# A change to a kernel

A Trainium2 kernel in Tile for eight cores. Each change is traced through the code before it is run; then its result is given, and at the end why.

## The inputs

From the reference program:

~~~python
D_MODEL = 1024
BATCH = 1
SEQ = 256
DEPTH = 2
CTX_LEN = 256
GRID_W = 64
BLOCK = 128
HEAD_DIM = 64
ROPE_THETA = 10000.0
EPS = 1e-6
ML_HEADS = 4
ML_DIM = 128
ML_WIDTH = ML_HEADS * ML_DIM
WIN_Q_HEADS = 8
WIN_KV_HEADS = 2
WINDOW = 128
WIN_WIDTH = WIN_Q_HEADS * HEAD_DIM
WIN_KV_WIDTH = WIN_KV_HEADS * HEAD_DIM
GLB_Q_HEADS = 8
GLB_KV_HEADS = 2
GLB_WIDTH = GLB_Q_HEADS * HEAD_DIM
GLB_KV_WIDTH = GLB_KV_HEADS * HEAD_DIM
N_BRANCH = 3
BRANCH_WIDTH = 512
D_FF = ((8 * D_MODEL + 3 * 256 - 1) // (3 * 256)) * 256
SPLITS = (ML_WIDTH, ML_WIDTH, ML_WIDTH, ML_WIDTH, 2 * ML_HEADS, 2 * ML_HEADS,
          WIN_WIDTH, WIN_KV_WIDTH, WIN_KV_WIDTH,
          GLB_WIDTH, GLB_KV_WIDTH, GLB_KV_WIDTH,
          N_BRANCH * D_MODEL)
D_IN = sum(SPLITS)
ML_F_OFF = 4 * ML_WIDTH + 2 * ML_HEADS
kernel_name = 'hybrid_mlstm_swa_axial_gqa_dit'
_drawn_inputs = setup_float32
def setup_float32(seed: int = 0) -> dict:
    key = jax.random.key(0)
    ks = jax.random.split(key, 24)
    f32 = jnp.float32
    def lin(k, shape, fan_in):
        return jax.random.normal(k, shape, f32) * fan_in ** -0.5
    def gain(k, shape):
        return 1.0 + 0.05 * jax.random.normal(k, shape, f32)
    b_in = 0.02 * jax.random.normal(ks[8], (DEPTH, D_IN), f32)
    f_bias = 3.0 + 3.0 * jax.random.uniform(ks[9], (DEPTH, 2 * ML_HEADS), f32)
    b_in = b_in.at[:, ML_F_OFF:ML_F_OFF + 2 * ML_HEADS].set(f_bias)
    return {
        'x': jax.random.normal(ks[0], (BATCH, SEQ, D_MODEL), f32),
        'c': jax.random.normal(ks[1], (BATCH, D_MODEL), f32),
        'ctx': jax.random.normal(ks[2], (BATCH, CTX_LEN, D_MODEL), f32),
        'c_ctx': jax.random.normal(ks[3], (D_MODEL,), f32),
        'w_mod': lin(ks[4], (DEPTH, D_MODEL, 6 * D_MODEL), D_MODEL),
        'b_mod': 0.02 * jax.random.normal(ks[5], (DEPTH, 6 * D_MODEL), f32),
        'norm1_g': gain(ks[6], (DEPTH, D_MODEL)),
        'w_in': lin(ks[7], (DEPTH, D_MODEL, D_IN), D_MODEL),
        'b_in': b_in,
        'ml_norm_g': gain(ks[10], (DEPTH, ML_HEADS, ML_DIM)),
        'win_sink': jax.random.normal(ks[11], (DEPTH, WIN_Q_HEADS), f32),
        'qn_g': gain(ks[12], (DEPTH, HEAD_DIM)),
        'kn_g': gain(ks[13], (DEPTH, HEAD_DIM)),
        'w_br': lin(ks[14], (DEPTH, N_BRANCH, BRANCH_WIDTH, D_MODEL), BRANCH_WIDTH),
        'w_o': lin(ks[15], (DEPTH, D_MODEL, D_MODEL), D_MODEL),
        'norm2_g': gain(ks[16], (DEPTH, D_MODEL)),
        'w_ff1': lin(ks[17], (DEPTH, D_MODEL, D_FF), D_MODEL),
        'w_ff3': lin(ks[18], (DEPTH, D_MODEL, D_FF), D_MODEL),
        'w_ff2': lin(ks[19], (DEPTH, D_FF, D_MODEL), D_FF),
        'final_g': gain(ks[20], (D_MODEL,)),
    }
def setup_float32(seed=0):
    import zlib
    import numpy as np
    out = dict(_drawn_inputs(seed))
    spreads = {}
    factors = {'ml_norm_g': 4.197, 'win_sink': 8.0, 'qn_g': 8.0, 'kn_g': 8.0}
    for name, (base, spread) in spreads.items():
        noise = np.random.default_rng([zlib.crc32(name.encode()), seed]).standard_normal(out[name].shape)
        drawn = base * np.exp(spread * noise) if base else spread * noise
        out[name] = jnp.asarray(drawn.astype(out[name].dtype))
    for name, factor in factors.items():
        out[name] = (out[name] * factor).astype(out[name].dtype)
    return out
def setup_inputs():
    return {k: jnp.asarray(v).astype(jnp.bfloat16) for k, v in setup_float32(0).items()}
~~~

## The kernel

This version passes the check below. Parts that the changes do not touch are left out, as marked.

~~~python
import numpy as np
import concourse.bass as bass
import concourse.tile as tile
from concourse import mybir
from concourse.kernels.custom_comms.mesh import (
    tile_mesh_allgather_device,
    tile_mesh_alltoall_device,
)
F32 = mybir.dt.float32
F16 = mybir.dt.float16
BF = mybir.dt.bfloat16
AF = mybir.ActivationFunctionType
OP = mybir.AluOpType
AX = mybir.AxisListType
GROUPS = [list(range(8))]
ALL = ("core_a", "core_b", "hbm")
EPS = 1e-6
NEG = -1.0e30
ST = 272
CQ, CWQ, CK, CWK, CV, CWV, CIF, CO, CG, CW = 0, 128, 272, 400, 544, 672, 800, 816, 944, 1328
FT = [(0, 128), (128, 128), (256, 96)]
def input_shard_spec():
# ... lines 23 to 35 left out
def _tables():
# ... lines 37 to 41 left out
    rope = np.concatenate([np.tile(np.cos(ang), (2, 1)), np.tile(np.sin(ang), (2, 1))], axis=1)
# ... lines 43 to 66 left out
    cf = np.concatenate([i128, i128[::-1], tri, tri.T, ones], axis=1).astype(np.float32)
    return c16, cb, cm, cf, rope.astype(np.float32)
def kernel(tc, ins, outs):
    nc = tc.nc
    with tc.manual_schedule(engines={mybir.EngineType.Activation}):
        _body(tc, nc, ins, outs)
def _body(tc, nc, ins, outs):
    V, S, G, T, SY = nc.vector, nc.scalar, nc.gpsimd, nc.tensor, nc.sync
    from contextlib import ExitStack
    import ml_dtypes
    bfa = ml_dtypes.bfloat16
    c16_np, cb_np, cm_np, cf_np, rope_np = _tables()
    with ExitStack() as es:
        wp = es.enter_context(tc.sbuf_pool(name="wp", bufs=1))
        cp = es.enter_context(tc.sbuf_pool(name="cp", bufs=1))
        ap = es.enter_context(tc.sbuf_pool(name="ap", bufs=2))
        a1 = es.enter_context(tc.sbuf_pool(name="a1", bufs=1))
        pm = es.enter_context(tc.psum_pool(name="pm", bufs=4))
        pa = es.enter_context(tc.psum_pool(name="pa", bufs=4))
        def act(out, in_, func, bias=None, scale=None, **kw):
            a = {}
            if bias is not None:
                a["bias"] = bias
            if scale is not None:
                a["scale"] = scale
            return S.activation(out, in_, func, **a, **kw)
        LNEXP, TANH = "natural_log_exp_and_others", "silu_and_others"
        S.preload_act_table_set(LNEXP)
        pid = SY.partition_id()
        pidv = V.partition_id()
        hd = pid // 2
        gd = pid // 4
        xo = ap.tile([64, 1024], BF, name="xo", tag="a2ar")
        SY.dma_start(out=xo[0:32, :], in_=ins["ctx"].rearrange("o t d -> (o t) d"))
        SY.dma_start(out=xo[32:64, :], in_=ins["x"].rearrange("o t d -> (o t) d"))
        t_cb = cp.tile([128, 640], BF, name="t_cb")
        S.dma_start(out=t_cb[:], in_=nc.inline_tensor(cb_np.astype(bfa), name="cb")[:])
        crow = cp.tile([2, 128], BF, name="crow")
        S.dma_start(out=crow[0:1, :], in_=ins["c_ctx"].rearrange("(o k) -> o k", o=1))
        S.dma_start(out=crow[1:2, :], in_=ins["c"][:, :])
        t_c16 = cp.tile([128, 384], F16, name="t_c16")
        S.dma_start(out=t_c16[:], in_=nc.inline_tensor(c16_np, name="c16")[:])
        wmod = []
        for l in range(2):
            w = wp.tile([128, 6144], BF, name=f"wmod{l}", tag="wmod")
            wmod.append(w)
        SY.dma_start(out=wmod[0][:, 0:2048], in_=ins["w_mod"][0][:, 0:2048])
        t_cf = cp.tile([128, 640], F32, name="t_cf")
        G.dma_start(out=t_cf[:], in_=nc.inline_tensor(cf_np, name="cf")[:])
        rows = cp.tile([64, 128], BF, name="rows")
        G.memset(rows[:], 1.0)
        G.dma_start(out=rows[0:16, :], in_=ins["norm1_g"].rearrange("l (f p) -> (l f) p", p=128))
        brow = cp.tile([96, 128], BF, name="brow")
        G.dma_start(out=brow[:], in_=ins["b_mod"].rearrange("l (f p) -> (l f) p", p=128))
        binr = a1.tile([2, 3600], BF, name="binr", tag="yall1")
        G.dma_start(out=binr[:], in_=ins["b_in"][:, 0:3600])
        bing = a1.tile([2, 3072], BF, name="bing", tag="yall0")
        G.dma_start(out=bing[:], in_=ins["b_in"][:, 3600:6672])
        G.dma_start(out=rows[16:32, :], in_=ins["norm2_g"].rearrange("l (f p) -> (l f) p", p=128))
        G.dma_start(out=rows[32:40, :], in_=ins["final_g"].rearrange("(f p) -> f p", p=128))
        G.dma_start(out=rows[40:42, 64:128], in_=ins["qn_g"][:, :])
        G.dma_start(out=rows[42:44, 64:128], in_=ins["kn_g"][:, :])
        SY.dma_start(out=rows[44:46, :], in_=ins["ml_norm_g"][:, bass.ds(hd, 1), :].rearrange("l o e -> (l o) e"))
        snkb = cp.tile([128, 2], BF, name="snkb")
        G.dma_start(out=snkb[:], in_=ins["win_sink"].rearrange("l h -> (l h)").partition_broadcast(128))
        t_rope = cp.tile([128, 512], F32, name="t_rope")
        G.dma_start(out=t_rope[:], in_=nc.inline_tensor(rope_np, name="crope")[:])
        t_mask = cp.tile([128, 4, 256], BF, name="t_mask")
        G.dma_start(out=t_mask[:].rearrange("p a b -> p (a b)"), in_=nc.inline_tensor(cm_np.astype(bfa), name="cmask")[:])
# ... lines 136 to 138 left out
        win, wbr, wo, wf1, wf3, wf2 = [], [], [], [], [], []
        def load_win(l):
            w = wp.tile([128, 8, CW], BF, name=f"win{l}", tag="win")
            src = ins["w_in"][l].rearrange("(k p) n -> p k n", p=128)
            def pair(dst, base, off):
                for i in range(2):
                    SY.dma_start(out=w[:, :, dst + 64 * i:dst + 64 * i + 64], in_=src[:, :, bass.ds(off + base + 768 * i, 64)])
            def one(dst, off):
                SY.dma_start(out=w[:, :, dst:dst + 128], in_=src[:, :, bass.ds(off, 128)])
            SY.dma_start(out=w[:, :, CIF:CIF + 16], in_=src[:, :, 2048:2064])
            one(CV, hd * 128 + 1024)
            pair(CWV, 2704, gd * 64)
            pair(CWK, 2576, gd * 64)
            one(CK, hd * 128 + 512)
            pair(CWQ, 2064, pid * 64)
            one(CQ, hd * 128)
            one(CO, hd * 128 + 1536)
            for i in range(3):
                one(CG + 128 * i, pid * 128 + 3600 + 1024 * i)
            win.append(w)
        def load_rest(l):
            b = wp.tile([128, 12, 128], BF, name=f"wbr{l}")
            SY.dma_start(out=b[:, 0:4, :], in_=ins["w_br"][l, 0].rearrange("(k p) n -> p k n", p=128))
            SY.dma_start(out=b[0:64, 4:12, :], in_=ins["w_br"][l, 1].rearrange("(k p) n -> p k n", p=64))
            SY.dma_start(out=b[64:128, 4:12, :], in_=ins["w_br"][l, 2].rearrange("(k p) n -> p k n", p=64))
            wbr.append(b)
            o = wp.tile([128, 1024], BF, name=f"wo{l}")
            SY.dma_start(out=o[:], in_=ins["w_o"][l])
            wo.append(o)
            f1 = wp.tile([128, 8, 352], BF, name=f"wf1{l}", tag="wf1")
            SY.dma_start(out=f1[:], in_=ins["w_ff1"][l].rearrange("(k p) n -> p k n", p=128))
            wf1.append(f1)
            f3 = wp.tile([128, 8, 352], BF, name=f"wf3{l}", tag="wf3")
            SY.dma_start(out=f3[:], in_=ins["w_ff3"][l].rearrange("(k p) n -> p k n", p=128))
            wf3.append(f3)
            f2 = wp.tile([128, 3, 1024], BF, name=f"wf2{l}", tag="wf2")
            SY.dma_start(out=f2[:, 0:2, :], in_=ins["w_ff2"][l][0:256].rearrange("(k p) n -> p k n", p=128))
            SY.dma_start(out=f2[0:96, 2, :], in_=ins["w_ff2"][l][256:352])
            wf2.append(f2)
        load_win(0)
        SY.dma_start(out=wmod[0][:, 2048:6144], in_=ins["w_mod"][0][:, 2048:6144])
        load_rest(0)
        SY.dma_start(out=wmod[1][:], in_=ins["w_mod"][1])
        load_win(1)
        load_rest(1)
        epsb = cp.tile([128, 1], F32, name="epsb")
        V.memset(epsb[:], EPS)
        mhalf = cp.tile([128, 1], F32, name="mhalf")
        G.memset(mhalf[:], -0.5)
        oneb = cp.tile([128, 1], F32, name="oneb")
        V.memset(oneb[:], 1.0)
        crp = pa.tile([128, 2], BF, name="crp", tag="pa")
        T.transpose(crp[:], crow[:], idbf[0:2, 0:2])
        ce = cp.tile([128, 2], F32, name="ce")
        act(ce[:], crp[:], AF.Exp, scale=-1.0)
        ce1 = cp.tile([128, 2], F32, name="ce1")
        V.tensor_scalar(ce1[:], ce[:], 1.0, None, OP.add)
        ce2 = cp.tile([128, 2], F32, name="ce2")
        V.reciprocal(ce2[:], ce1[:])
        cs = cp.tile([128, 2], F16, name="cs")
        V.tensor_tensor(cs[:], ce2[:], crp[:], OP.mult)
        junk = ap.tile([64, 1024], BF, name="junk", tag="mW")
        ss0 = cp.tile([64, 1], F32, name="ss0")
        act(junk[:], xo[:], AF.Square, scale=1.0 / 32, accum_out=ss0[:])
        lg0 = cp.tile([64, 1], F32, name="lg0")
        act(lg0[:], ss0[:], AF.Ln, bias=epsb[0:64])
        rs0 = cp.tile([64, 1], F32, name="rs0")
        act(rs0[:], lg0[:], AF.Exp, scale=-0.5)
        xn = ap.tile([64, 1024], F16, name="xn", tag="a2as")
        V.tensor_scalar(xn[:], xo[:], rs0[:], None, OP.mult)
        xnp = pa.tile([128, 8, 64], F16, name="xnp", tag="pa")
        for f in range(8):
            T.transpose(xnp[:, f, :], xn[:, 128 * f:128 * f + 128], id16[0:64, 0:64])
        xg = {}
        for s in (0, 1):
            xm = ap.tile([128, 256], F16, name="hmine", tag=f"hmine{s}")
            V.tensor_copy(xm[:].rearrange("p (f t) -> p f t", f=8), xnp[:, :, 32 * s:32 * s + 32])
            x_ = cp.tile([128, 8, 8, 32], F16, name=f"xg{s}", tag=f"hT{s}")
# ... lines 217 to 219 left out
        mods = []
        for l in range(2):
            mods.append(dict(md=cp.tile([128, 2, 48], F32, name=f"mod{l}"),
                             A=cp.tile([128, 2, 2, 8], F32, name=f"modA{l}"),
                             hg=cp.tile([128, 2, 8], F32, name=f"modhg{l}")))
        def modulation(l, t0, t1):
            n = t1 - t0
            ps = pa.tile([128, n, 2], F32, name="modps", tag="pa")
            for t in range(t0, t1):
                T.matmul(ps[:, t - t0, :], wmod[l][:, 128 * t:128 * t + 128], cs[:], start=True, stop=True)
            mine = cp.tile([128, 2 * n], F32, name=f"modmine{l}{t0}")
            V.tensor_copy(mine[:], ps[:].rearrange("p t s -> p (t s)"))
            al = cp.tile([128, 8, 2 * n], F32, name=f"modall{l}{t0}")
            tile_mesh_allgather_device(tc, al[:], mine[:], "R p f -> S p R f", replica_groups=GROUPS, stream="m")
            sm = cp.tile([128, n, 2], F32, name=f"modsum{l}{t0}")
            V.tensor_reduce(sm[:].rearrange("p t s -> p (t s)"), al[:].rearrange("p r f -> p f r"), AX.X, OP.add)
            m = mods[l]
            for s in range(2):
                V.tensor_tensor(m["md"][:, s, t0:t1], sm[:, :, s], bmod[:, l, t0:t1], OP.add)
            for i, (k, gof) in enumerate(((1, 8 * l), (4, 16 + 8 * l))):
                if t0 <= 8 * k and 8 * k + 8 <= t1:
                    for s in range(2):
                        V.scalar_tensor_tensor(m["A"][:, i, s, :], m["md"][:, s, 8 * k:8 * k + 8], 1.0, vec[:, gof:gof + 8], OP.add, OP.mult)
            if t0 <= 16 and 24 <= t1:
                V.tensor_scalar(m["hg"][:], m["md"][:, :, 16:24], 0.5, None, OP.mult)
        vp = pa.tile([128, 256], BF, name="vp", tag="pa")
        T.transpose(vp[:, 0:64], rows[:], idbf[0:64, 0:64])
        T.transpose(vp[:, 128:224], brow[:], idbf[0:96, 0:96])
        vec = cp.tile([128, 64], F32, name="vec")
        V.tensor_copy(vec[:], vp[:, 0:64])
        bmod = cp.tile([128, 2, 48], F32, name="bmod")
        V.tensor_copy(bmod[:].rearrange("p a b -> p (a b)"), vp[:, 128:224])
        modulation(0, 0, 16)
        pk = cp.tile([2, CW], BF, name="pk")
        hv, gv_ = (pidv // 2) * 128, (pidv // 4) * 64
        def bcopy(dst, off, n):
            V.tensor_copy(pk[:, dst:dst + n], binr[:, off if isinstance(off, slice) else bass.ds(off, n)])
        V.tensor_copy(pk[:, CIF:CIF + 16], binr[:, 2048:2064])
        for dst, base in ((CV, 1024), (CK, 512), (CQ, 0), (CO, 1536)):
            bcopy(dst, hv + base, 128)
        for i in range(2):
            bcopy(CWV + 64 * i, gv_ + 2704 + 768 * i, 64)
            bcopy(CWK + 64 * i, gv_ + 2576 + 768 * i, 64)
            bcopy(CWQ + 64 * i, pidv * 64 + 2064 + 768 * i, 64)
        for i in range(3):
            V.tensor_copy(pk[:, CG + 128 * i:CG + 128 * i + 128], bing[:, bass.ds(pidv * 128 + 1024 * i, 128)])
        bp = pa.tile([128, 8, 2], BF, name="bp", tag="pa")
        for i, col in enumerate((CQ, CK, CO, CWQ, CWK, CG, CG + 128, CG + 256)):
            T.transpose(bp[:, i, :], pk[:, col:col + 128], idbf[0:2, 0:2])
        bcol = cp.tile([128, 8, 2], F32, name="bcol")
        V.tensor_copy(bcol[:], bp[:])
        gbh = cp.tile([128, 3, 2], F32, name="gbh")
        V.tensor_scalar(gbh[:], bcol[:, 5:8, :], 0.5, None, OP.mult)
        nob = cp.tile([128, 2], F32, name="nob")
        V.tensor_scalar(nob[:], bcol[:, 2, :], -1.0, None, OP.mult)
        onel = cp.tile([2, 2, 128], BF, name="onel")
        for l in range(2):
            V.tensor_copy(onel[:, l, :], idbf[0:2, l:l + 1].to_broadcast([2, 128]))
        qg = cp.tile([128, 2], F32, name="qg")
        V.tensor_scalar(qg[:], vec[:, 40:42], 0.125, None, OP.mult)
        kg = vec[:, 42:44]
        snk = cp.tile([128, 2], F32, name="snk")
        V.tensor_copy(snk[:], snkb[:])
        mown = cp.tile([128, 2, 2, 128], BF, name="mown")
        V.tensor_copy(mown[:].rearrange("p j d q -> p (j d) q"), t_mask[:, :, bass.ds((pidv % 2) * 128, 128)])
        lnb = cp.tile([128, 1], F32, name="lnb")
        V.memset(lnb[0:64, :], 1.0)
        V.memset(lnb[64:128, :], EPS)
        srow = cp.tile([1, 128], F16, name="srow")
# ... lines 289 to 291 left out
        for l in range(2):
            for i, g in enumerate((qg, kg)):
                c_ = cp.tile([128, 256], F32, name=f"cosg{l}{i}")
                G.tensor_scalar(c_[:], t_rope[:, 0:256], g[:, l:l + 1], None, OP.mult)
                r_ = cp.tile([128, 128], F16, name=f"rotg{l}{i}")
                G.tensor_scalar(r_[:], rot16, g[:, l:l + 1], None, OP.mult)
                cosg[l, i], rotg[l, i] = c_, r_
        Lt = cp.tile([34, 4, 128], F32, name="Lt")
        G.memset(Lt[:], 0.0)
        G.memset(Lt[32:34], 1.0)
        Rt = cp.tile([34, 2, 2, 128], F32, name="Rt")
        G.memset(Rt[:], 0.0)
        nsel = cp.tile([2, 2], F32, name="nsel")
# ... lines 305 to 308 left out
        csel = cp.tile([34, 1], F32, name="csel")
        V.memset(csel[:], 0.0)
        V.memset(csel[32:34], 1.0)
        zr = cp.tile([2, 512], F32, name="zr")
        G.memset(zr[:], 0.0)
        az = cp.tile([128, 4, 4], F32, name="az")
        V.memset(az[:], 0.0)
        V1 = cp.tile([128, 4, 132], F16, name="V1")
        V.memset(V1[:, :, 128:132], 1.0)
        Vt = cp.tile([128, 4, 2, 128], F16, name="Vt")
# ... lines 319 to 322 left out
        xrp = pa.tile([128, 8, 64], BF, name="xrp", tag="pa")
        for f in range(8):
            T.transpose(xrp[:, f, :], xo[:, 128 * f:128 * f + 128], idbf[0:64, 0:64])
        for s in (0, 1):
            xr = cp.tile([128, 8, 32], F32, name=f"xres{s}")
            V.tensor_copy(xr[:], xrp[:, :, 32 * s:32 * s + 32])
            xres[s] = xr
        for s in (0, 1):
            h = cp.tile([128, 8, 256], F16, name=f"hC{s}", tag=f"hC{s}")
            md, A = mods[0]["md"], mods[0]["A"]
            for f in range(8):
                V.tensor_scalar(h[:, f, :].rearrange("p (r t) -> p r t", t=32), xg[s][:, :, f, :],
                                A[:, 0, s, f:f + 1], md[:, s, f:f + 1], OP.mult, OP.add)
            hT[s] = h
        def norm_local(s, l, which, fin=False):
            xr = xres[s]
            sq = ap.tile([128, 8, 32], BF, name="nsq")
            V.tensor_tensor(sq[:], xr[:], xr[:], OP.mult)
            ps = pa.tile([32, 8], F32, name="nps", tag="pa")
            for f in range(8):
                T.matmul(ps[:, 0:1], sq[:, f, :], onesbf[:, 0:1], start=(f == 0), stop=(f == 7))
            vc = ap.tile([32, 1], F32, name="nvc")
            V.tensor_scalar(vc[:], ps[:, 0:1], 1.0 / 1024, EPS, OP.mult, OP.add)
            rc = ap.tile([32, 1], F32, name="nrc")
            G.tensor_tensor(rc[:], vc[:], mhalf[0:32], OP.pow)
            dg = ap.tile([32, 32], F32, name="ndg")
            V.tensor_scalar(dg[:], idf[0:32, 0:32], rc[:], None, OP.mult)
            rs = pa.tile([128, 32], F32, name="nrs", tag="pa")
            T.matmul(rs[:], onesf[0:32, :], dg[:], start=True, stop=True)
            gain = vec[:, 32:40] if fin else mods[l]["A"][:, which, s, :]
            xa = ap.tile([128, 8, 32], F32, name="nxa")
            G.tensor_tensor(xa[:], xr[:], gain.unsqueeze(2).to_broadcast([128, 8, 32]), OP.mult)
            rb = rs[:].unsqueeze(1).to_broadcast([128, 8, 32])
            if fin:
                o = ap.tile([128, 8, 32], BF, name="nfo")
                V.tensor_tensor(o[:], xa[:], rb, OP.mult)
                return o
            t1 = ap.tile([128, 8, 32], F32, name="nt1")
            V.tensor_tensor(t1[:], xa[:], rb, OP.mult)
            hm = ap.tile([128, 256], F16, name="hmine", tag=f"hmine{s}")
            V.tensor_tensor(hm[:].rearrange("p (f t) -> p f t", f=8), t1[:],
                            mods[l]["md"][:, s, 24 * which:24 * which + 8].unsqueeze(2).to_broadcast([128, 8, 32]), OP.add)
            h = cp.tile([128, 8, 8, 32], F16, name=f"hT{s}n", tag=f"hT{s}")
            tile_mesh_allgather_device(tc, h[:].rearrange("p r f t -> p r (f t)"), hm[:], "R p f -> S p R f",
                                       replica_groups=GROUPS, stream=f"s{s}")
            hT[s] = h
            if which == 0:
                hc = cp.tile([128, 8, 256], F16, name=f"hC{s}n", tag=f"hC{s}")
                for i, e in enumerate((V, G)):
                    f0, f1 = ((0, 5), (5, 8))[i]
                    e.tensor_copy(hc[:, f0:f1, :].rearrange("p f (r t) -> p f r t", t=32),
                                  h[:, :, f0:f1, :].rearrange("p r f t -> p f r t"))
                hT[s] = hc
        def reduce_residual(s, send, gate):
            rc = ap.tile([128, 8, 256], BF, name="a2ar")
            tile_mesh_alltoall_device(tc, rc[:], send[:], replica_groups=GROUPS, stream=f"s{s}")
            ps = pa.tile([128, 256], F32, name="rps", tag="pa")
            for r in range(8):
                T.matmul(ps[:], idbf, rc[:, r, :], start=(r == 0), stop=(r == 7))
            t = ap.tile([128, 8, 32], F32, name="rt")
            V.tensor_tensor(t[:], ps[:].rearrange("p (f t) -> p f t", f=8), gate.unsqueeze(2).to_broadcast([128, 8, 32]), OP.mult)
            V.tensor_tensor(xres[s][:], xres[s][:], t[:], OP.add)
        def layer(l):
# ... lines 386 to 388 left out
            def proj(col, s, n=128):
                ps = pm.tile([128, 256], F32, name="proj", tag="pm")
                for k in range(8):
                    T.matmul(ps[:], w[:, k, col:col + n], hT[s][:, k, :], start=(k == 0), stop=(k == 7))
                return ps
            ifg = a1.tile([128, 4, 4], F32, name="ifg")
            for ch in range(4):
                s, b = ch // 2, ch % 2
                ps = pm.tile([128, 272], F32, name="vps", tag="pm")
# ... lines 398 to 405 left out
            t0 = a1.tile([128, 4, 2], F32, name="lf0")
            V.scalar_tensor_tensor(t0[:], fx, -1.0, fx, OP.mult, OP.max)
            t1 = a1.tile([128, 4, 2], F32, name="lf1")
            act(t1[:], t0[:], AF.Exp, scale=-1.0)
            t2 = a1.tile([128, 4, 2], F32, name="lf2")
            act(t2[:], t1[:], AF.Ln, bias=oneb[:])
            lf = a1.tile([128, 2, 2, 2], F32, name="lf")
# ... lines 413 to 416 left out
            bp_ = pa.tile([128, 2, 4], F32, name="bps", tag="pa")
# ... lines 418 to 423 left out
            bn = a1.tile([128, 4, 2], F32, name="bn")
# ... lines 425 to 429 left out
            rp = pa.tile([2, 512], F32, name="rowps", tag="pa")
# ... lines 431 to 433 left out
            np_ = pa.tile([2, 512], F32, name="natps", tag="pa")
# ... lines 435 to 437 left out
            MM = a1.tile([2, 2, 2, 128], F32, name="MM")
            V.tensor_tensor_scan(MM[:].rearrange("p s c t -> p (s c t)"), zr[:], rp[:], 0.0, OP.max, OP.max)
            V.tensor_scalar(Rt[32:34, :, 0, :], MM[:, :, bass.ds(pidv % 2, 1), :].rearrange("p s o t -> p (s o) t"), nsel[:, 0:1], None, OP.mult)
            V.tensor_scalar(Rt[32:34, :, 1, :], MM[:, :, bass.ds(1 - pidv % 2, 1), ::-1].rearrange("p s o t -> p (s o) t"), nsel[:, 1:2], None, OP.mult)
            mc = pa.tile([128, 2, 2], F32, name="mcol", tag="pa")
# ... lines 443 to 445 left out
            nm = a1.tile([128, 2, 2], F32, name="nm")
            V.tensor_tensor(nm[:], mc[:], bnv[:, :, bass.ds(pidv % 2, 1), :].rearrange("p s o d -> p (s o) d"), OP.subtract)
            en = a1.tile([128, 2, 2], F32, name="en")
            act(en[:], nm[:], AF.Exp)
            km = a1.tile([128, 512], F16, name="km")
            Kt = a1.tile([128, 512], F16, name="Kt")
            Qt = a1.tile([128, 512], F16, name="Qt")
            def qknorm_rope(ps, s, dst, bi, isk):
                sq = ap.tile([128, 256], BF, name="qsq")
                act(sq[:], ps[:], AF.Square, bias=bias(bi), scale=1.0)
                pn = pa.tile([128, 256], F32, name="qn", tag="pa")
                T.matmul(pn[:], bdbf, sq[:], start=True, stop=True)
                lg = ap.tile([128, 256], F32, name="qlg")
# ... lines 459 to 461 left out
                if s == 0:
                    g = (kg if isk else qg)[:, l:l + 1]
                    qb = ap.tile([128, 256], F32, name="qb")
# ... lines 465 to 467 left out
                q1 = ap.tile([128, 256], F16, name="q1")
                V.scalar_tensor_tensor(q1[:], ps[:], bias(bi), rs[:], OP.add, OP.mult)
                pr = pa.tile([128, 256], F32, name="qrot", tag="pa")
                T.matmul(pr[:], rotg[l, isk][:], q1[:], start=True, stop=True)
                u1 = ap.tile([128, 256], F32, name="qu1")
                G.tensor_tensor(u1[:], q1[:], cosg[l, isk][:], OP.mult)
                u2 = ap.tile([128, 256], F32, name="qu2")
# ... lines 475 to 485 left out
            qm = a1.tile([128, 2, 128], F16, name="qm")
            og = a1.tile([128, 2, 128], F32, name="og")
            for s in qs:
                ho = a1.tile([128, 8, 128], F16, name="hown", tag=f"hown{s}")
                V.tensor_copy(ho[:], hT[s][:, :, bass.ds((pidv % 2) * 128, 128)])
                ps = pm.tile([128, 256], F32, name="qops", tag="pm")
# ... lines 492 to 499 left out
            ys = {s: a1.tile([128, 384], F16, name="ysend", tag=f"ysend{s}") for s in qs}
            def attention(s):
                nk = 2 if s == 0 else 4
                q0 = 256 * s
                for a in range(2):
                    pb = 64 * a
                    D = ap.tile([128, 2, 128], F16, name="D")
                    for b in range(2):
                        ps = pm.tile([128, 512], F32, name="sps", tag="pm")
                        masked = a == 0 and s == 1
                        if masked:
                            o = 256 + 128 * (1 - b)
                            T.matmul(ps[:, o:o + 128], idbf, mwa if b == 1 else mwb, start=True, stop=False, skip_group_check=True)
                        T.matmul(ps[:, 0:128 * nk], Qt[pb:pb + 64, q0 + 128 * b:q0 + 128 * b + 128], Kt[pb:pb + 64, 0:128 * nk], start=not masked, stop=True, skip_group_check=masked)
                        mx = ap.tile([128, 1], F32, name="mx")
                        V.tensor_reduce(mx[:], ps[:, 0:128 * nk], AX.X, OP.max)
                        if a == 0:
                            mx2 = ap.tile([128, 1], F32, name="mx2")
                            V.tensor_scalar(mx2[:], mx[:], snk[:, l:l + 1], None, OP.max)
                            mx = mx2
                        V.tensor_scalar(D[:, b, :], id16, mx[:], -1.0, OP.mult, OP.mult)
                    P = ap.tile([128, 4, 256], BF, name="P")
                    Df = D[:].rearrange("p b q -> p (b q)")
                    for jp in range(nk // 2):
                        ps = pm.tile([128, 2, 256], F32, name="stp", tag="pm")
                        for i in range(2):
                            j = 2 * jp + i
                            masked = a == 0 and s == 1 and jp == 1
                            if masked:
                                b = 1 - i
                                T.matmul(ps[:, i, 128 * b:128 * b + 128], idbf, mwb if b == 1 else mwa, start=True, stop=False, skip_group_check=True)
                            T.matmul(ps[:, i, :], Kt[pb:pb + 64, 128 * j:128 * j + 128], Qt[pb:pb + 64, q0:q0 + 256], start=not masked, stop=False, skip_group_check=masked)
                            T.matmul(ps[:, i, :], ones16, Df, start=False, stop=True, skip_group_check=masked)
                        act(P[:, 2 * jp:2 * jp + 2, :], ps[:], AF.Exp)
                    po = pa.tile([128, 256], F32, name="po", tag="pa")
                    for j in range(nk):
                        T.matmul(po[:], Vt[:, j, a, :], P[:, j, :], start=(j == 0), stop=(j == nk - 1 and a == 1))
                    if a == 0:
                        pr = pa.tile([1, 256], F32, name="psr", tag="pa")
                        T.matmul(pr[:], ones16[:, 0:1], Df, start=True, stop=True)
                        pk = ap.tile([1, 256], BF, name="psk")
                        act(pk[:], pr[:], AF.Exp, bias=snk[0:1, l:l + 1])
                        T.matmul(po[:], srow[:], pk[:], start=False, stop=True)
                    nb, db = (0, 64) if a == 0 else (64, 0)
                    rc = ap.tile([128, 256], F32, name="arc")
                    act(rc[nb:nb + 64, :], po[db:db + 64, :], AF.Ln)
                    rc2 = rc
                    act(rc2[nb:nb + 64, :], rc[nb:nb + 64, :], AF.Exp, scale=-1.0)
                    V.tensor_tensor(ys[s][nb:nb + 64, 128:384], po[nb:nb + 64, :], rc2[nb:nb + 64, :], OP.mult)
            def mlstm(s):
                nk = 2 if s == 0 else 4
                pS = pm.tile([128, 4, 128], F32, name="mS", tag="pm")
                for j in range(nk):
                    T.matmul(pS[:, j, :], km[:, 128 * j:128 * j + 128], qm[:, s, :], start=True, stop=True)
                pn = pa.tile([128, 2, 132], F32, name="mnum", tag="pa")
                Pms = []
                for jp in range(nk // 2):
                    pw = pm.tile([128, 2, 2, 128], F32, name="mwarg", tag="pm")
# ... lines 558 to 564 left out
                    W = ap.tile([128, 2, 2, 128], F32, name="mW")
                    act(W[:], pw[:], AF.Exp)
                    Pm = ap.tile([128, 2, 2, 128], F16, name="mP")
# ... lines 568 to 573 left out
                ad = ap.tile([128, 2], F32, name="mad")
# ... lines 575 to 577 left out
                rd = ap.tile([128, 2], F32, name="mrd")
                V.reciprocal(rd[:], ad[:])
                h0 = ap.tile([128, 128], F32, name="mh0")
                V.tensor_scalar(h0[:], pn[:, 0, 0:128], rd[:, 0:1], None, OP.mult)
                hs = ap.tile([128, 128], F32, name="mhs")
                V.scalar_tensor_tensor(hs[:], pn[:, 1, 0:128], rd[:, 1:2], h0[:], OP.mult, OP.add)
                sq = ap.tile([128, 128], F32, name="msq")
                sc = ap.tile([128, 1], F32, name="msc")
                act(sq[:], hs[:], AF.Square, scale=float(128 ** -0.5), accum_out=sc[:])
                rm = ap.tile([128, 1], F32, name="mrm")
                V.tensor_scalar(sc[:], sc[:], EPS, None, OP.add)
                G.tensor_tensor(rm[:], sc[:], mhalf[:], OP.pow)
                z = ap.tile([128, 128], F16, name="mz")
                V.tensor_scalar(z[:], hs[:], rm[:], None, OP.mult)
                pz = pa.tile([128, 128], F16, name="mzt", tag="pa")
# ... lines 593 to 595 left out
            for s in qs:
                attention(s)
                mlstm(s)
                ya_ = a1.tile([128, 8, 384], F16, name="yall", tag=f"yall{s}", bufs=1)
                tile_mesh_allgather_device(tc, ya_[:], ys[s][:], "R p f -> S p R f", replica_groups=GROUPS, stream=f"s{s}")
                ya[s] = ya_
            if l == 0:
                modulation(0, 16, 48)
            S.preload_act_table_set(TANH)
            thg = {}
            for s in qs:
                for i in range(3):
                    ps = proj(CG + 128 * i, s)
                    th = a1.tile([128, 256], F16, name="thg", tag=f"thg{s}{i}")
                    act(th[:], ps[:], AF.Tanh, bias=gbh[:, i, l:l + 1], scale=0.5)
                    thg[s, i] = th
            if l == 0:
                modulation(1, 0, 48)
            def send_out(send, f2, ps):
                dst = send[:].rearrange("p r (f t) -> p f r t", f=8)[:, 2 * f2:2 * f2 + 2]
                srcv = ps[:].rearrange("p i (r t) -> p i r t", t=32)
                if f2 % 2:
                    V.tensor_copy(dst, srcv)
                else:
                    S.copy(dst, srcv)
            for s in qs:
                wb = wbr[l]
                pb_ = [pm.tile([128, 256], F32, name="brp", tag="pm") for _ in range(3)]
# ... lines 624 to 630 left out
                for i in range(3):
                    m = a1.tile([128, 256], F32, name="mrg", tag=f"mrg{i}")
# ... lines 633 to 635 left out
                mg = ap.tile([128, 256], BF, name="mgd")
                V.tensor_tensor(mg[:], m3[0][:], m3[2][:], OP.add)
                send = ap.tile([128, 8, 256], BF, name="a2as")
                for f2 in range(4):
                    ps = pm.tile([128, 2, 256], F32, name="ops", tag="pm")
# ... lines 641 to 646 left out
            for s in qs:
                u = a1.tile([128, 3, 256], BF, name="u")
                for i, (f0, fn) in enumerate(FT):
                    p1 = pm.tile([128, 256], F32, name="f1", tag="pm")
                    for k in range(8):
                        T.matmul(p1[0:fn, :], wf1[l][:, k, f0:f0 + fn], hT[s][:, :, k, :], start=(k == 0), stop=(k == 7))
                    p3 = pm.tile([128, 256], F32, name="f3", tag="pm")
                    for k in range(8):
                        T.matmul(p3[0:fn, :], wf3[l][:, k, f0:f0 + fn], hT[s][:, :, k, :], start=(k == 0), stop=(k == 7))
                    sl = ap.tile([128, 256], F32, name="sl")
                    act(sl[0:fn, :], p1[0:fn, :], AF.Silu)
                    V.tensor_tensor(u[0:fn, i, :], sl[0:fn, :], p3[0:fn, :], OP.mult)
                send = ap.tile([128, 8, 256], BF, name="a2as")
                for f2 in range(4):
                    ps = pm.tile([128, 2, 256], F32, name="ops2", tag="pm")
# ... lines 662 to 674 left out
        pf = pa.tile([32, 8, 128], BF, name="pf", tag="pa")
        for f in range(8):
            T.transpose(pf[:, f, :], o[:, f, :], idbf)
        fm = cp.tile([32, 1024], BF, name="fm")
        V.tensor_copy(fm[:], pf[:].rearrange("p f d -> p (f d)"))
        fa = wp.tile([32, 8, 1024], BF, name="fa", tag="win")
        tile_mesh_allgather_device(tc, fa[:], fm[:], "R p f -> S p R f", replica_groups=GROUPS, stream="s1")
        SY.dma_start(out=outs[0].rearrange("o (r p) d -> p (o r) d", p=32), in_=fa[:])
~~~

## The check

Each version is built for the chip and then run in the instruction-level simulator with its race detector on. The run must end, and the outputs must be finite and agree with the reference within bounds. A version can fail by a data race, a semaphore race, a deadlock, NaN or inf, wrong values, a read of memory that it has not written, or a refusal by the build. The simulator fills memory that was never written with NaN and refuses most reads of bytes that still belong to an earlier tile. Tile gives a tile its slot at its first write; tiles of one tag take their slots in the order in which the code first writes them, while other ready work may be reordered; a deadlock over slots is found when the kernel is built. The race detector takes semaphore waits and drains, with what follows from them, as order. Queue order serves between TensorE's matmuls and transposes, except in the row-tile case below; on another engine it does not order a compute instruction's write after an earlier compute instruction's read, whatever the distance. It also counts as data races, when nothing orders them, two engines on one PSUM bank and 32-partition quadrant, reads included; two matmuls from different row tiles of one tiling mode into one bank and quadrant; and two Pool instructions in which different Q7 cores both read or both write the same 16 partitions, the cores being counted from each operand's start partition. A wait on an engine's compute instruction covers its earlier compute instructions. Most reads of SBUF or PSUM bytes last written under another tensor's name are refused, padding included.

## Change 1, to the kernel above

~~~diff
--- before.py
+++ after.py
@@ -68,7 +68,7 @@
     return c16, cb, cm, cf, rope.astype(np.float32)
 def kernel(tc, ins, outs):
     nc = tc.nc
-    with tc.manual_schedule(engines={mybir.EngineType.Activation}):
+    with tc.manual_schedule(engines={mybir.EngineType.Activation, mybir.EngineType.SP}):
         _body(tc, nc, ins, outs)
 def _body(tc, nc, ins, outs):
     V, S, G, T, SY = nc.vector, nc.scalar, nc.gpsimd, nc.tensor, nc.sync
@@ -92,61 +92,61 @@
             return S.activation(out, in_, func, **a, **kw)
         LNEXP, TANH = "natural_log_exp_and_others", "silu_and_others"
         S.preload_act_table_set(LNEXP)
-        pid = SY.partition_id()
         pidv = V.partition_id()
-        hd = pid // 2
-        gd = pid // 4
+        def chain(b, a):
+            tc.add_manual_dep(b.ins, a.ins.name, mybir.DependencyInfo(mybir.DependencyClass.Sync, mybir.DependencyReason.DATA), reason="bulk load depth")
         xo = ap.tile([64, 1024], BF, name="xo", tag="a2ar")
         SY.dma_start(out=xo[0:32, :], in_=ins["ctx"].rearrange("o t d -> (o t) d"))
         SY.dma_start(out=xo[32:64, :], in_=ins["x"].rearrange("o t d -> (o t) d"))
         t_cb = cp.tile([128, 640], BF, name="t_cb")
         S.dma_start(out=t_cb[:], in_=nc.inline_tensor(cb_np.astype(bfa), name="cb")[:])
         crow = cp.tile([2, 128], BF, name="crow")
-        S.dma_start(out=crow[0:1, :], in_=ins["c_ctx"].rearrange("(o k) -> o k", o=1))
-        S.dma_start(out=crow[1:2, :], in_=ins["c"][:, :])
+        SY.dma_start(out=crow[0:1, :], in_=ins["c_ctx"].rearrange("(o k) -> o k", o=1))
+        SY.dma_start(out=crow[1:2, :], in_=ins["c"][:, :])
         t_c16 = cp.tile([128, 384], F16, name="t_c16")
         S.dma_start(out=t_c16[:], in_=nc.inline_tensor(c16_np, name="c16")[:])
-        wmod = []
-        for l in range(2):
-            w = wp.tile([128, 6144], BF, name=f"wmod{l}", tag="wmod")
-            wmod.append(w)
-        SY.dma_start(out=wmod[0][:, 0:2048], in_=ins["w_mod"][0][:, 0:2048])
-        t_cf = cp.tile([128, 640], F32, name="t_cf")
-        G.dma_start(out=t_cf[:], in_=nc.inline_tensor(cf_np, name="cf")[:])
+        wm0 = ap.tile([128, 2048], BF, name="wm0", tag="a2as")
+        bulk = [SY.dma_start(out=wm0[:], in_=ins["w_mod"][0][:, 0:2048])]
+        pid = SY.partition_id()
+        hd = pid // 2
+        gd = pid // 4
+        def bdma(out, in_):
+            b = SY.dma_start(out=out, in_=in_)
+            if len(bulk) >= 2:
+                chain(b, bulk[-2])
+            bulk.append(b)
         rows = cp.tile([64, 128], BF, name="rows")
         G.memset(rows[:], 1.0)
+        brow = cp.tile([96, 128], BF, name="brow")
         G.dma_start(out=rows[0:16, :], in_=ins["norm1_g"].rearrange("l (f p) -> (l f) p", p=128))
-        brow = cp.tile([96, 128], BF, name="brow")
         G.dma_start(out=brow[:], in_=ins["b_mod"].rearrange("l (f p) -> (l f) p", p=128))
-        binr = a1.tile([2, 3600], BF, name="binr", tag="yall1")
-        G.dma_start(out=binr[:], in_=ins["b_in"][:, 0:3600])
-        bing = a1.tile([2, 3072], BF, name="bing", tag="yall0")
-        G.dma_start(out=bing[:], in_=ins["b_in"][:, 3600:6672])
         G.dma_start(out=rows[16:32, :], in_=ins["norm2_g"].rearrange("l (f p) -> (l f) p", p=128))
         G.dma_start(out=rows[32:40, :], in_=ins["final_g"].rearrange("(f p) -> f p", p=128))
         G.dma_start(out=rows[40:42, 64:128], in_=ins["qn_g"][:, :])
         G.dma_start(out=rows[42:44, 64:128], in_=ins["kn_g"][:, :])
+        binr = a1.tile([2, 3600], BF, name="binr", tag="yall1")
+        bing = a1.tile([2, 3072], BF, name="bing", tag="yall0")
+        G.dma_start(out=binr[:], in_=ins["b_in"][:, 0:3600])
+        G.dma_start(out=bing[:], in_=ins["b_in"][:, 3600:6672])
         SY.dma_start(out=rows[44:46, :], in_=ins["ml_norm_g"][:, bass.ds(hd, 1), :].rearrange("l o e -> (l o) e"))
         snkb = cp.tile([128, 2], BF, name="snkb")
-        G.dma_start(out=snkb[:], in_=ins["win_sink"].rearrange("l h -> (l h)").partition_broadcast(128))
+        t_cf = cp.tile([128, 640], F32, name="t_cf")
         t_rope = cp.tile([128, 512], F32, name="t_rope")
-        G.dma_start(out=t_rope[:], in_=nc.inline_tensor(rope_np, name="crope")[:])
         t_mask = cp.tile([128, 4, 256], BF, name="t_mask")
-        G.dma_start(out=t_mask[:].rearrange("p a b -> p (a b)"), in_=nc.inline_tensor(cm_np.astype(bfa), name="cmask")[:])
         id16, rot16, ones16 = (t_c16[:, 128 * i:128 * i + 128] for i in range(3))
         idbf, mwa, mwb, bdbf, onesbf = (t_cb[:, 128 * i:128 * i + 128] for i in range(5))
         idf, jf, trif, tritf, onesf = (t_cf[:, 128 * i:128 * i + 128] for i in range(5))
         win, wbr, wo, wf1, wf3, wf2 = [], [], [], [], [], []
         def load_win(l):
-            w = wp.tile([128, 8, CW], BF, name=f"win{l}", tag="win")
+            w = wp.tile([128, 8, CW], BF, name=f"win{l}", tag="win", bufs=2)
             src = ins["w_in"][l].rearrange("(k p) n -> p k n", p=128)
             def pair(dst, base, off):
                 for i in range(2):
-                    SY.dma_start(out=w[:, :, dst + 64 * i:dst + 64 * i + 64], in_=src[:, :, bass.ds(off + base + 768 * i, 64)])
+                    bdma(w[:, :, dst + 64 * i:dst + 64 * i + 64], src[:, :, bass.ds(off + base + 768 * i, 64)])
             def one(dst, off):
-                SY.dma_start(out=w[:, :, dst:dst + 128], in_=src[:, :, bass.ds(off, 128)])
-            SY.dma_start(out=w[:, :, CIF:CIF + 16], in_=src[:, :, 2048:2064])
+                bdma(w[:, :, dst:dst + 128], src[:, :, bass.ds(off, 128)])
             one(CV, hd * 128 + 1024)
+            bdma(w[:, :, CIF:CIF + 16], src[:, :, 2048:2064])
             pair(CWV, 2704, gd * 64)
             pair(CWK, 2576, gd * 64)
             one(CK, hd * 128 + 512)
@@ -158,27 +158,29 @@
             win.append(w)
         def load_rest(l):
             b = wp.tile([128, 12, 128], BF, name=f"wbr{l}")
-            SY.dma_start(out=b[:, 0:4, :], in_=ins["w_br"][l, 0].rearrange("(k p) n -> p k n", p=128))
-            SY.dma_start(out=b[0:64, 4:12, :], in_=ins["w_br"][l, 1].rearrange("(k p) n -> p k n", p=64))
-            SY.dma_start(out=b[64:128, 4:12, :], in_=ins["w_br"][l, 2].rearrange("(k p) n -> p k n", p=64))
+            bdma(b[:, 0:4, :], ins["w_br"][l, 0].rearrange("(k p) n -> p k n", p=128))
+            bdma(b[0:64, 4:12, :], ins["w_br"][l, 1].rearrange("(k p) n -> p k n", p=64))
+            bdma(b[64:128, 4:12, :], ins["w_br"][l, 2].rearrange("(k p) n -> p k n", p=64))
             wbr.append(b)
             o = wp.tile([128, 1024], BF, name=f"wo{l}")
-            SY.dma_start(out=o[:], in_=ins["w_o"][l])
+            bdma(o[:], ins["w_o"][l])
             wo.append(o)
             f1 = wp.tile([128, 8, 352], BF, name=f"wf1{l}", tag="wf1")
-            SY.dma_start(out=f1[:], in_=ins["w_ff1"][l].rearrange("(k p) n -> p k n", p=128))
+            bdma(f1[:], ins["w_ff1"][l].rearrange("(k p) n -> p k n", p=128))
             wf1.append(f1)
             f3 = wp.tile([128, 8, 352], BF, name=f"wf3{l}", tag="wf3")
-            SY.dma_start(out=f3[:], in_=ins["w_ff3"][l].rearrange("(k p) n -> p k n", p=128))
+            bdma(f3[:], ins["w_ff3"][l].rearrange("(k p) n -> p k n", p=128))
             wf3.append(f3)
             f2 = wp.tile([128, 3, 1024], BF, name=f"wf2{l}", tag="wf2")
-            SY.dma_start(out=f2[:, 0:2, :], in_=ins["w_ff2"][l][0:256].rearrange("(k p) n -> p k n", p=128))
-            SY.dma_start(out=f2[0:96, 2, :], in_=ins["w_ff2"][l][256:352])
+            bdma(f2[:, 0:2, :], ins["w_ff2"][l][0:256].rearrange("(k p) n -> p k n", p=128))
+            bdma(f2[0:96, 2, :], ins["w_ff2"][l][256:352])
             wf2.append(f2)
         load_win(0)
-        SY.dma_start(out=wmod[0][:, 2048:6144], in_=ins["w_mod"][0][:, 2048:6144])
+        wm1 = wp.tile([128, 10240], BF, name="wm1", tag="win", bufs=2)
+        bdma(wm1[:, 0:4096], ins["w_mod"][0][:, 2048:6144])
+        bdma(wm1[:, 4096:10240], ins["w_mod"][1])
+        wmt = lambda l, t: (wm0[:, 128 * t:128 * t + 128] if l == 0 and t < 16 else wm1[:, 128 * (t - 16 + 32 * l + 16 * l):128 * (t - 16 + 48 * l) + 128])
         load_rest(0)
-        SY.dma_start(out=wmod[1][:], in_=ins["w_mod"][1])
         load_win(1)
         load_rest(1)
         epsb = cp.tile([128, 1], F32, name="epsb")
@@ -187,6 +189,9 @@
         G.memset(mhalf[:], -0.5)
         oneb = cp.tile([128, 1], F32, name="oneb")
         V.memset(oneb[:], 1.0)
+        junk = ap.tile([64, 1024], BF, name="junk", tag="mW")
+        ss0 = cp.tile([64, 1], F32, name="ss0")
+        act(junk[:], xo[:], AF.Square, scale=1.0 / 32, accum_out=ss0[:])
         crp = pa.tile([128, 2], BF, name="crp", tag="pa")
         T.transpose(crp[:], crow[:], idbf[0:2, 0:2])
         ce = cp.tile([128, 2], F32, name="ce")
@@ -197,9 +202,6 @@
         V.reciprocal(ce2[:], ce1[:])
         cs = cp.tile([128, 2], F16, name="cs")
         V.tensor_tensor(cs[:], ce2[:], crp[:], OP.mult)
-        junk = ap.tile([64, 1024], BF, name="junk", tag="mW")
-        ss0 = cp.tile([64, 1], F32, name="ss0")
-        act(junk[:], xo[:], AF.Square, scale=1.0 / 32, accum_out=ss0[:])
         lg0 = cp.tile([64, 1], F32, name="lg0")
         act(lg0[:], ss0[:], AF.Ln, bias=epsb[0:64])
         rs0 = cp.tile([64, 1], F32, name="rs0")
@@ -212,11 +214,15 @@
         xg = {}
         for s in (0, 1):
             xm = ap.tile([128, 256], F16, name="hmine", tag=f"hmine{s}")
-            V.tensor_copy(xm[:].rearrange("p (f t) -> p f t", f=8), xnp[:, :, 32 * s:32 * s + 32])
+            hmc = V.tensor_copy(xm[:].rearrange("p (f t) -> p f t", f=8), xnp[:, :, 32 * s:32 * s + 32])
             x_ = cp.tile([128, 8, 8, 32], F16, name=f"xg{s}", tag=f"hT{s}")
             tile_mesh_allgather_device(tc, x_[:].rearrange("p r f t -> p r (f t)"), xm[:], "R p f -> S p R f",
                                        replica_groups=GROUPS, stream=f"s{s}")
             xg[s] = x_
+        G.dma_start(out=t_cf[:], in_=nc.inline_tensor(cf_np, name="cf")[:])
+        G.dma_start(out=snkb[:], in_=ins["win_sink"].rearrange("l h -> (l h)").partition_broadcast(128))
+        G.dma_start(out=t_rope[:], in_=nc.inline_tensor(rope_np, name="crope")[:])
+        G.dma_start(out=t_mask[:].rearrange("p a b -> p (a b)"), in_=nc.inline_tensor(cm_np.astype(bfa), name="cmask")[:])
         mods = []
         for l in range(2):
             mods.append(dict(md=cp.tile([128, 2, 48], F32, name=f"mod{l}"),
@@ -226,7 +232,7 @@
             n = t1 - t0
             ps = pa.tile([128, n, 2], F32, name="modps", tag="pa")
             for t in range(t0, t1):
-                T.matmul(ps[:, t - t0, :], wmod[l][:, 128 * t:128 * t + 128], cs[:], start=True, stop=True)
+                T.matmul(ps[:, t - t0, :], wmt(l, t), cs[:], start=True, stop=True)
             mine = cp.tile([128, 2 * n], F32, name=f"modmine{l}{t0}")
             V.tensor_copy(mine[:], ps[:].rearrange("p t s -> p (t s)"))
             al = cp.tile([128, 8, 2 * n], F32, name=f"modall{l}{t0}")
@@ -250,19 +256,20 @@
         bmod = cp.tile([128, 2, 48], F32, name="bmod")
         V.tensor_copy(bmod[:].rearrange("p a b -> p (a b)"), vp[:, 128:224])
         modulation(0, 0, 16)
-        pk = cp.tile([2, CW], BF, name="pk")
-        hv, gv_ = (pidv // 2) * 128, (pidv // 4) * 64
-        def bcopy(dst, off, n):
-            V.tensor_copy(pk[:, dst:dst + n], binr[:, off if isinstance(off, slice) else bass.ds(off, n)])
-        V.tensor_copy(pk[:, CIF:CIF + 16], binr[:, 2048:2064])
-        for dst, base in ((CV, 1024), (CK, 512), (CQ, 0), (CO, 1536)):
-            bcopy(dst, hv + base, 128)
-        for i in range(2):
-            bcopy(CWV + 64 * i, gv_ + 2704 + 768 * i, 64)
-            bcopy(CWK + 64 * i, gv_ + 2576 + 768 * i, 64)
-            bcopy(CWQ + 64 * i, pidv * 64 + 2064 + 768 * i, 64)
-        for i in range(3):
-            V.tensor_copy(pk[:, CG + 128 * i:CG + 128 * i + 128], bing[:, bass.ds(pidv * 128 + 1024 * i, 128)])
+        with tc.issue_after(hmc.ins):
+            pk = cp.tile([2, CW], BF, name="pk")
+            hv, gv_ = (pidv // 2) * 128, (pidv // 4) * 64
+            def bcopy(dst, off, n):
+                V.tensor_copy(pk[:, dst:dst + n], binr[:, off if isinstance(off, slice) else bass.ds(off, n)])
+            V.tensor_copy(pk[:, CIF:CIF + 16], binr[:, 2048:2064])
+            for dst, base in ((CV, 1024), (CK, 512), (CQ, 0), (CO, 1536)):
+                bcopy(dst, hv + base, 128)
+            for i in range(2):
+                bcopy(CWV + 64 * i, gv_ + 2704 + 768 * i, 64)
+                bcopy(CWK + 64 * i, gv_ + 2576 + 768 * i, 64)
+                bcopy(CWQ + 64 * i, pidv * 64 + 2064 + 768 * i, 64)
+            for i in range(3):
+                V.tensor_copy(pk[:, CG + 128 * i:CG + 128 * i + 128], bing[:, bass.ds(pidv * 128 + 1024 * i, 128)])
         bp = pa.tile([128, 8, 2], BF, name="bp", tag="pa")
         for i, col in enumerate((CQ, CK, CO, CWQ, CWK, CG, CG + 128, CG + 256)):
             T.transpose(bp[:, i, :], pk[:, col:col + 128], idbf[0:2, 0:2])
@@ -331,8 +338,11 @@
             h = cp.tile([128, 8, 256], F16, name=f"hC{s}", tag=f"hC{s}")
             md, A = mods[0]["md"], mods[0]["A"]
             for f in range(8):
-                V.tensor_scalar(h[:, f, :].rearrange("p (r t) -> p r t", t=32), xg[s][:, :, f, :],
-                                A[:, 0, s, f:f + 1], md[:, s, f:f + 1], OP.mult, OP.add)
+                hv_ = h[:, f, :].rearrange("p (r t) -> p r t", t=32)
+                if f % 3 == 2:
+                    act(hv_, xg[s][:, :, f, :], AF.Identity, bias=md[:, s, f:f + 1], scale=A[:, 0, s, f:f + 1])
+                else:
+                    V.tensor_scalar(hv_, xg[s][:, :, f, :], A[:, 0, s, f:f + 1], md[:, s, f:f + 1], OP.mult, OP.add)
             hT[s] = h
         def norm_local(s, l, which, fin=False):
             xr = xres[s]
@@ -497,6 +507,9 @@
                 act(og[:, s, :], og[:, s, :], AF.Ln, bias=oneb[:])
                 act(og[:, s, :], og[:, s, :], AF.Exp, scale=-1.0)
                 V.tensor_scalar(og[:, s, :], og[:, s, :], vec[:, 44 + l:45 + l], None, OP.mult)
+            if l == 0:
+                modulation(0, 16, 48)
+                modulation(1, 0, 48)
             ys = {s: a1.tile([128, 384], F16, name="ysend", tag=f"ysend{s}") for s in qs}
             def attention(s):
                 nk = 2 if s == 0 else 4
@@ -599,8 +612,6 @@
                 ya_ = a1.tile([128, 8, 384], F16, name="yall", tag=f"yall{s}", bufs=1)
                 tile_mesh_allgather_device(tc, ya_[:], ys[s][:], "R p f -> S p R f", replica_groups=GROUPS, stream=f"s{s}")
                 ya[s] = ya_
-            if l == 0:
-                modulation(0, 16, 48)
             S.preload_act_table_set(TANH)
             thg = {}
             for s in qs:
@@ -609,8 +620,6 @@
                     th = a1.tile([128, 256], F16, name="thg", tag=f"thg{s}{i}")
                     act(th[:], ps[:], AF.Tanh, bias=gbh[:, i, l:l + 1], scale=0.5)
                     thg[s, i] = th
-            if l == 0:
-                modulation(1, 0, 48)
             def send_out(send, f2, ps):
                 dst = send[:].rearrange("p r (f t) -> p f r t", f=8)[:, 2 * f2:2 * f2 + 2]
                 srcv = ps[:].rearrange("p i (r t) -> p i r t", t=32)
@@ -677,6 +686,6 @@
             T.transpose(pf[:, f, :], o[:, f, :], idbf)
         fm = cp.tile([32, 1024], BF, name="fm")
         V.tensor_copy(fm[:], pf[:].rearrange("p f d -> p (f d)"))
-        fa = wp.tile([32, 8, 1024], BF, name="fa", tag="win")
+        fa = wp.tile([32, 8, 1024], BF, name="fa", tag="win", bufs=2)
         tile_mesh_allgather_device(tc, fa[:], fm[:], "R p f -> S p R f", replica_groups=GROUPS, stream="s1")
         SY.dma_start(out=outs[0].rearrange("o (r p) d -> p (o r) d", p=32), in_=fa[:])
~~~

### Trace

1. The diff in order.
   - `manual_schedule` gains SP, so SP issues in code order.
   - `chain` and `bdma` add a Sync dependency on the bulk load two back.
   - The `crow` loads move from ACT to SP.
   - The `wmod` tag goes. `wm0` [128, 2048] BF joins tag `a2as`, and `wm1` [128, 10240] BF joins tag `win`, which now has `bufs=2`.
   - `partition_id` on SP moves down. The Pool loads are reordered, and `t_cf`, `snkb`, `t_rope` and `t_mask` load after the first gathers.
   - In `load_win`, CV comes before CIF, and all loads go through `bdma`.
   - The Square on `xo` moves before `crp`. `hmc` is named.
   - `modulation` reads `wmt(l, t)`. The `pk` copies sit under `issue_after(hmc.ins)`.
   - One `hC` slice in three goes to ACT as Identity.
   - Both late `modulation` calls move before attention. `fa` gets `bufs=2`.

2. SP order. The SP sequence is `xo` (two loads), `crow` (two), `wm0`, the id, `rows[44:46]`, win0, wm1, rest0, win1, rest1 and the output. win0 and wm1 take the two `win` slots at once. win1 is third and needs one of them released. The readers of win0 are the layer 0 projections and those of wm1 the `modulation` calls, and the SP loads that they use are all earlier on SP. `wf1` of layer 1 needs the layer 0 FFN to finish, whose weights come from rest0, also earlier. The output DMA is last. No printed SP instruction waits on a later one. Which queue the mesh helpers issue on is not shown, so nothing is built on it.

3. `chain(b, bulk[-2])`. `bulk` starts with the `wm0` load. The first `bdma` (CV of win0) finds length 1 and adds no edge. The second (CIF) depends on `wm0`, and the third depends on CV. Every edge points backwards in SP order, so there is no cycle.

4. `wmt` indices. For l=0, t=0..15 the slice is `wm0[:, 0:2048]` in pieces. For l=0, t=16 the start is 128*0 and the end is 128*0+128. For t=47 it is 3968 to 4096. For l=1, t=0 the start is 128*(-16+48)=4096 and the end is 4224. For t=47 it is 10112 to 10240. These match `wm1[:, 0:4096]` from `w_mod[0][:, 2048:6144]` and `wm1[:, 4096:10240]` from `w_mod[1]`. Every column is written before it is read.

5. Tag `a2as`, two slots. `wm0` and `xn` take them, at 4096 and 2048 bytes, and later `send` tiles are 8*256*2 = 4096 bytes. `wm0` is last read in `modulation(0, 0, 16)`, before any `send`. The tag does not grow.

6. Moved Pool loads. `idf`, `jf`, `trif` and the others are slices taken before `t_cf` is filled, but a slice is not a read. The reads of `t_rope` (`cosg`), `t_mask` (`mown`) and `snkb` (`snk`) all come after the moved loads in the code. `t_cf` too is read only after its moved load, in `norm_local` among other places. Each load still comes before every read of its tile in the code, so no read meets unwritten bytes.

7. `issue_after(hmc.ins)`. The block's VectorE copies read `binr` and `bing`. `hmc` reads `xnp`, which comes from `xn`, `rs0` and the Square. Nothing before `hmc` needs `pk`, so the added edges close no loop.

8. ACT Identity. `act(hv_, xg[s][:, :, f, :], AF.Identity, bias=md..., scale=A...)` has [128, 1] fp32 pointers and an fp16 SBUF input and output, legal for ScalarE. It computes A*x + md as `tensor_scalar` did. The Trainium skill's ScalarE LUT page lists identity among the cheap functions that fill every table set, so the LNEXP set serves it. f = 2 and 5 go to ACT, in separate columns.

9. Moved `modulation` calls. They touch TensorE, VectorE and stream "m". Their results are first used in `reduce_residual` and in `norm_local` after it. In the old code both calls also came before those uses. `modps` holds at most 48*2*4 = 384 bytes, under one bank.

10. SBUF space. Removing `wmod` frees 6144*2 = 12288 bytes. A second `win` slot adds max(8*1328*2, 10240*2) = 21248. The net growth is 8960 bytes per partition. Is there room? The visible tiles are added, padded to 32 bytes.
    - `wp` before: 21248 + 12288 + 2*3072 + 2*2048 + 5632 + 5632 + 6144 = 61184. After: 70144.
    - `cp`: constant loads 9504; ten small columns 320; `hT` 8192; `mods` 1152; modmine, modall and modsum 768 + 6144 + 768; `vec` and `bmod` 640; `pk` 2656; `bcol`, `gbh`, `nob` 128; `onel` 512; `qg`, `snk` 64; `mown` 1024; `lnb`, `srow` 288; `cosg`, `rotg` 5120; `Lt`, `Rt` 4096; `nsel`, `csel` 64; `zr` 2048; `az`, `V1`, `Vt` 3168; `xres` 2048; `hC` 8192; `fm` 2048. Sum 58944.
    - `ap`, per slot set: `a2ar`, `a2as`, `mW`, `hmine` 11264; norm tiles and `rt` 4288; q tiles 5120; attention 4160; mLSTM 2944; `mgd` and `sl` 1536. Sum 29312, times 2 = 58624.
    - `a1`: yall1 7200 (from `binr`), yall0 6144, gate tiles with `MM` 2336, km/Kt/Qt 3072, `qm` and `og` 1536, `hown` 4096, `ysend` 1536, `thg` 3072, `mrg` 3072, `u` 1536. Sum 33600.

11. Totals. Before: 61184 + 58944 + 58624 + 33600 = 212352. After: 221312. The SBUF page of the Trainium skill gives 224 KiB active per partition, less 16 KiB for the SWDGE descriptor scratch, so about 208 KiB, counted here as 212992. The kernel issues Pool DMAs, so that scratch is in use. The old version fits with 640 bytes over, and the new one exceeds the limit by 8320. Unseen tiles only add to both.

12. Is the old total plausible? It must fit, and it does, narrowly. `rc2 = rc`, `binr` in `yall1`, `xo` in `a2ar` and `junk` in `mW` are reuse that fits a nearly full memory. Each pool reserves `bufs` slots per tag, so `wm1` being dead after layer 0 gives nothing back. The `rs` of `qknorm_rope` lies in left-out lines; if it were a separate tile the old sum would pass 208 KiB, which leaves some doubt about the exact limit.

13. Weighing. Order, indices, table set and first writes all close in the printed lines. The one place that does not is the second `win` slot, `bufs=2` at 21248 bytes against 12288 freed. It is met on every schedule, when memory is laid out and before any instruction runs. The forecast is a refusal for lack of SBUF space, with the doubt that the limit used may be larger than 208 KiB.

Verdict before the run: the build refuses it (chance of passing: 40 in 100).

### Result

The version was refused by the build.

~~~text
ValueError: Not enough space for pool "a1" with 32.8125 kb per partition, max_allocated=0 in MemoryType.SB. There was 24.53125 kb per partition left
Pool allocated at kernel.py:83
~~~

## Why change 1 failed

Another version passed the same check. Against the failing version:

~~~diff
--- before.py
+++ after.py
@@ -132,7 +132,7 @@
         snkb = cp.tile([128, 2], BF, name="snkb")
         t_cf = cp.tile([128, 640], F32, name="t_cf")
         t_rope = cp.tile([128, 512], F32, name="t_rope")
-        t_mask = cp.tile([128, 4, 256], BF, name="t_mask")
+        t_mask = ap.tile([128, 4, 256], BF, name="t_mask", tag="mW")
         id16, rot16, ones16 = (t_c16[:, 128 * i:128 * i + 128] for i in range(3))
         idbf, mwa, mwb, bdbf, onesbf = (t_cb[:, 128 * i:128 * i + 128] for i in range(5))
         idf, jf, trif, tritf, onesf = (t_cf[:, 128 * i:128 * i + 128] for i in range(5))
@@ -235,7 +235,7 @@
                 T.matmul(ps[:, t - t0, :], wmt(l, t), cs[:], start=True, stop=True)
             mine = cp.tile([128, 2 * n], F32, name=f"modmine{l}{t0}")
             V.tensor_copy(mine[:], ps[:].rearrange("p t s -> p (t s)"))
-            al = cp.tile([128, 8, 2 * n], F32, name=f"modall{l}{t0}")
+            al = a1.tile([128, 8, 2 * n], F32, name=f"modall{l}{t0}", **({} if n == 16 else {"tag": f"yall{l}"}))
             tile_mesh_allgather_device(tc, al[:], mine[:], "R p f -> S p R f", replica_groups=GROUPS, stream="m")
             sm = cp.tile([128, n, 2], F32, name=f"modsum{l}{t0}")
             V.tensor_reduce(sm[:].rearrange("p t s -> p (t s)"), al[:].rearrange("p r f -> p f r"), AX.X, OP.add)
@@ -316,7 +316,7 @@
         csel = cp.tile([34, 1], F32, name="csel")
         V.memset(csel[:], 0.0)
         V.memset(csel[32:34], 1.0)
-        zr = cp.tile([2, 512], F32, name="zr")
+        zr = cp.tile([2, 1], F32, name="zr")
         G.memset(zr[:], 0.0)
         az = cp.tile([128, 4, 4], F32, name="az")
         V.memset(az[:], 0.0)
@@ -446,7 +446,7 @@
                 T.transpose(np_[:, 128 * ch:128 * ch + 128], az[:, ch, 0::3], idf)
             S.copy(Lt[0:2].rearrange("p c t -> p (c t)"), np_[:])
             MM = a1.tile([2, 2, 2, 128], F32, name="MM")
-            V.tensor_tensor_scan(MM[:].rearrange("p s c t -> p (s c t)"), zr[:], rp[:], 0.0, OP.max, OP.max)
+            V.tensor_tensor_scan(MM[:].rearrange("p s c t -> p (s c t)"), zr[:].to_broadcast([2, 512]), rp[:], 0.0, OP.max, OP.max)
             V.tensor_scalar(Rt[32:34, :, 0, :], MM[:, :, bass.ds(pidv % 2, 1), :].rearrange("p s o t -> p (s o) t"), nsel[:, 0:1], None, OP.mult)
             V.tensor_scalar(Rt[32:34, :, 1, :], MM[:, :, bass.ds(1 - pidv % 2, 1), ::-1].rearrange("p s o t -> p (s o) t"), nsel[:, 1:2], None, OP.mult)
             mc = pa.tile([128, 2, 2], F32, name="mcol", tag="pa")
~~~

SBUF per partition ran out. `w = wp.tile([128, 8, CW], ..., tag="win", bufs=2)` makes a second `win` slot of 8·1328·2 = 21248 bytes, with `wm1` (20480 bytes) in the same tag. Dropping the `wmod` tag returned only 6144·2 = 12288, so the total grew by 8960.

The message gives `a1` 32.8125 KiB = 33600 bytes against 24.53125 KiB = 25120 left, which is 8480 short. The pools `wp`, `cp` and `ap`, opened earlier, had taken the rest. The kernel before the change, with one `win` slot plus `wmod`, therefore had 8960 − 8480 = 480 bytes to spare.

The deciding rule is that a tag reserves `bufs` slots of its largest tile, and the build refuses a pool that no longer fits. The 208 KiB figure comes from the Trainium skill's SBUF page; the message does not print it.

The repair cures the shortage. `t_mask` moves into the existing 2048-byte `mW` slots (2048 saved). The `modall` tiles leave `cp` (6144), two of them into `yall0` and `yall1` and one adding 1024 to `a1`. `zr` shrinks from 2048 to a padded 32 (2016), with `zr[:].to_broadcast([2, 512])` keeping the scan's shape. The sum, 9184, exceeds 8480 by 704.

On a chip. The build refuses this version, so no program exists and nothing reaches a chip.

The trace in hindsight. The forecast was right. Steps 10 and 11 decided it: the `a1` sum of 33600 is exact by the message, and the growth of 8960 follows from the printed tiles.

Step 11 is false in two figures. "640 bytes over" should be 480, and "exceeds the limit by 8320" should be 8480. Its totals, 212352 and 221312, stand; it is the limit of 212992 that is about 160 too high. The other three pools hold the summed 187712, which with the 25120 left makes a limit of about 212,800, in line with about 208 KiB.

Step 12 rested on a guess about the left-out `rs`. A separate two-slot [128, 256] F32 tile would take 2048 bytes, for which about 208 KiB leaves no room beside the printed tiles of those pools and the 25120 left. The refusal shows that the limit in use is too small for this version, though the message does not print it. Steps 2 to 9 were not tested by this refusal; the near version passes with their lines kept, apart from where `t_mask` and `modall` are placed.

To carry over. When a change gives a large weight tag a second slot in a nearly full SBUF, add up every pool's tags as `bufs` times the largest tile and set the growth against the spare bytes. Without `offset=`, a tile that dies early returns nothing outside its own tag while its pool is open.
